# A change to a kernel

A Trainium2 kernel in Tile. Each change is traced through the code before it is run; then its result is given, and at the end why.

## The inputs

From the reference program:

~~~python
D_MODEL = 1024
BATCH = 1
SEQ = 128
DEPTH = 1
DEC_BATCH = 1
DEC_SEQ = 2048
PAST_LEN = 128
GRID_W = 64
D_MIX = D_MODEL
D_CONV = D_MIX // 2
D_MLSTM = D_MIX - D_CONV
N_HEADS = 4
HEAD_DIM = D_MLSTM // N_HEADS
N_GATES = 4 * N_HEADS
D_IN = 3 * D_CONV + 4 * D_MLSTM + N_GATES
D_FF = ((8 * D_MODEL // 3 + 127) // 128) * 128
CHUNK = 128
EPS = 1e-6
kernel_name = 'hymba_conv_mlstm_diffusion_step'
_drawn_inputs = setup_inputs
def setup_inputs(seed: int = 0) -> dict:
    key = jax.random.key(seed)
    ks = jax.random.split(key, 24)
    nrm = lambda k, shape, scale: scale * jax.random.normal(k, shape, jnp.float32)
    forget_bias = jnp.linspace(3.0, 6.0, N_HEADS)
    gate_offset = jnp.zeros((4, N_HEADS), jnp.float32).at[1].set(forget_bias).at[3].set(forget_bias)
    return {
        'x_prompt': nrm(ks[0], (BATCH, SEQ, D_MODEL), 1.0),
        'x_sample': nrm(ks[1], (DEC_BATCH, DEC_SEQ, D_MODEL), 1.0),
        'state_C': nrm(ks[2], (DEC_BATCH, DEPTH, 2, N_HEADS, HEAD_DIM, HEAD_DIM), 0.5),
        'state_n': nrm(ks[3], (DEC_BATCH, DEPTH, 2, N_HEADS, HEAD_DIM), 0.5),
        'state_m': nrm(ks[4], (DEC_BATCH, DEPTH, 2, N_HEADS), 1.0),
        'c': nrm(ks[5], (DEC_BATCH, D_MODEL), 1.0),
        'c_ctx': nrm(ks[6], (D_MODEL,), 1.0),
        'w_mod': nrm(ks[7], (DEPTH, D_MODEL, 6 * D_MODEL), D_MODEL ** -0.5),
        'b_mod': nrm(ks[8], (DEPTH, 6 * D_MODEL), 0.02),
        'norm1': 1.0 + nrm(ks[9], (DEPTH, D_MODEL), 0.02),
        'w_in': nrm(ks[10], (DEPTH, D_MODEL, D_IN), D_MODEL ** -0.5),
        'b_gate': gate_offset + nrm(ks[11], (DEPTH, 4, N_HEADS), 0.1),
        'conv_sc_w': nrm(ks[12], (DEPTH, 3, D_CONV), 3 ** -0.5),
        'conv_sc_b': nrm(ks[13], (DEPTH, D_CONV), 0.02),
        'mh_norm': 1.0 + nrm(ks[14], (DEPTH, D_MLSTM), 0.02),
        'w_out': nrm(ks[15], (DEPTH, D_MIX, D_MODEL), D_MIX ** -0.5),
        'norm2': 1.0 + nrm(ks[16], (DEPTH, D_MODEL), 0.02),
        'w_up': nrm(ks[17], (DEPTH, D_MODEL, 2 * D_FF), D_MODEL ** -0.5),
        'conv_ffn_w': nrm(ks[18], (DEPTH, 3, 2 * D_FF), 3 ** -0.5),
        'conv_ffn_b': nrm(ks[19], (DEPTH, 2 * D_FF), 0.02),
        'w_down': nrm(ks[20], (DEPTH, D_FF, D_MODEL), D_FF ** -0.5),
        'final_norm': 1.0 + nrm(ks[21], (D_MODEL,), 0.02),
    }
def setup_inputs(seed=0):
    import zlib
    import numpy as np
    out = dict(_drawn_inputs(seed))
    spreads = {}
    factors = {'state_C': 8.0,
     'state_n': 8.0,
     'state_m': 8.0,
     'conv_sc_b': 6.361,
     'mh_norm': 8.0,
     'norm2': 5.013,
     'conv_ffn_b': 6.142,
     'final_norm': 2.752}
    for name, (base, spread) in spreads.items():
        noise = np.random.default_rng([zlib.crc32(name.encode()), seed]).standard_normal(out[name].shape)
        drawn = base * np.exp(spread * noise) if base else spread * noise
        out[name] = __import__('jax').numpy.asarray(drawn.astype(out[name].dtype))
    for name, factor in factors.items():
        out[name] = (out[name] * factor).astype(out[name].dtype)
    return out
~~~

## The kernel

This version passes the check below. Parts that the changes do not touch are left out, as marked.

~~~python
from contextlib import ExitStack
from itertools import chain, count, islice
import numpy as np
import concourse.bass as bass
import concourse.tile as tile
from concourse import mybir
from concourse._compat import with_exitstack
F32 = mybir.dt.float32
F32R = mybir.dt.float32r
AF = mybir.ActivationFunctionType
ALU = mybir.AluOpType
AX = mybir.AxisListType
PSUM = bass.MemoryType.PSUM
DRAM = bass.MemoryType.DRAM
P = 128
D = 1024
KT = 8
NCH = 17
T = NCH * P
NL = 16
# ... lines 21 to 26 stand in the diff
WN = 1056
BL = [(i, min(384, T - i)) for i in range(0, T, 384)]
NU = 1088
HALF = ((0, 288, 2), (1152, 512, 1))
SW = 2304
BA = (0, 1, 2)
BB = (3, 4, 5)
def bc(ap, shape):
    return ap.to_broadcast(shape)
def chunks(b):
    t0, n = BL[b]
    return range(t0 // P, (t0 + n) // P)
def spans(t0, t1):
    return [(a, b, v) for a, b, v in ((t0, min(t1, P), 0), (max(t0, P), t1, 1)) if a < b]
@with_exitstack
def hymba_kernel(ctx: ExitStack, tc: tile.TileContext, I, O):
    nc = tc.nc
    V, S, G, PE, Q = nc.vector, nc.scalar, nc.gpsimd, nc.tensor, nc.sync
    dr = ctx.enter_context(tc.tile_pool(name="dr", bufs=1, space=DRAM))
    cst = ctx.enter_context(tc.tile_pool(name="cst", bufs=1))
    pst = ctx.enter_context(tc.tile_pool(name="pst", bufs=1, space=PSUM))
    kD = dr.tile([H, P, T], F32, name="kD")
    qD = dr.tile([H, P, T], F32, name="qD")
    oD = dr.tile([H, P, T], F32, name="oD")
    vD = dr.tile([NCH, P, H, 129], F32, name="vD")
    sD = dr.tile([2, NL, P, 2, 2, 129], F32, name="sD")
    nD = dr.tile([NCH * H, 2, 2, P], F32, name="nD")
    yD = dr.tile([KT, P, T], F32, name="yD")
    xD = dr.tile([KT, P, T], F32, name="xD")
# ... lines 56 to 61 stand in the diff
        return t
    cs = const("cs", I["cc"], [P, KT, 2])
    ident = cst.tile([P, P], F32, name="ident")
    ones = cst.tile([P, P], F32, name="ones")
    V.memset(ones, 1.0)
    mhalf = cst.tile([P, 4], F32, name="mhalf")
    V.memset(mhalf, -0.5)
    csil = cst.tile([P, KT, 2], F32, name="csil")
    S.activation(csil, cs, AF.Silu)
    modT = cst.tile([P, 48, 2], F32, name="modT")
    ab = cst.tile([P, 2, KT, 2], F32, name="ab")
    rc = cst.tile([P, NCH], F32, name="rc")
    bmod = cst.tile([P, 48], F32, name="bmod")
    nrm = cst.tile([P, 3, KT], F32, name="nrm")
    fw = cst.tile([P, 2 * FT, 4], F32, name="fw")
    ssp = ctx.enter_context(tc.tile_pool(name="ssp", bufs=2))
    def run(g, side=None, every=1):
        for i, _ in enumerate(g):
            if side and i % every == 0:
                next(side, None)
    def load_w(src, n=1024):
        st = wp.tile([P, WN], F32, name="wst", bufs=2)
        Q.dma_start(st[:, :n], src)
        wh = wp.tile([P, WN], F32R, name="wh")
        S.activation(wh[:, :n], st[:, :n], AF.Copy)
        wl = wp.tile([P, WN], F32R, name="wl")
        for a in (0, n // 2):
            G.tensor_sub(wl[:, a:a + n // 2], st[:, a:a + n // 2], wh[:, a:a + n // 2].bitcast(F32))
        return wh, wl
    def affine(n, k0, k1):
        s0 = 8 if n == 0 else 32
        V.scalar_tensor_tensor(ab[:, n, k0:k1], modT[:, s0 + k0:s0 + k1, :], 1.0,
                               bc(nrm[:, n, k0:k1, None], [P, k1 - k0, 2]), op0=ALU.add, op1=ALU.mult)
    def inv_rms(ss, n, r):
        nch = (n + P - 1) // P
        ps = pst.tile([P, 512], F32, name="st")
        for i in range(nch):
            w = min(P, n - i * P)
            PE.matmul(ps[:w, i:i + 1], ss[:, i * P:i * P + w], ones[:, 0:1], start=True, stop=True)
        for i0, i1, w in ((0, n // P, P), (n // P, nch, n % P)):
            if i0 < i1 and w:
                V.tensor_scalar(r[:w, i0:i1], ps[:w, i0:i1], 1.0 / D, EPS, op0=ALU.mult, op1=ALU.add)
                G.tensor_tensor(r[:w, i0:i1], r[:w, i0:i1], mhalf[:w, i0:i1], op=ALU.pow)
    def spread(r, n):
        ps = pst.tile([P, 512], F32, name="st")
        for i in range((n + P - 1) // P):
            w = min(P, n - i * P)
            PE.matmul(ps[:, i * P:i * P + w], bc(r[:w, i:i + 1], [w, P]), ident[:w, :w], start=True, stop=True)
        return ps
    def load_x(b, src, pool, name, bufs):
        t0, n = BL[b]
        xt = []
        for kh in range(2):
            x = pool.tile([P, 4, 384], F32, name=name, bufs=bufs)
            Q.dma_start(x[:, :, :n], src[4 * kh:4 * kh + 4, :, t0:t0 + n].rearrange("k p t -> p k t"))
            xt.append(x)
        return xt
    def rcol(b):
        t0, n = BL[b]
        return rc[:, t0 // P:(t0 + n) // P]
    def squares(b, xt):
        n = BL[b][1]
        ss = ssp.tile([P, 384], F32, name="ss")
        for k in range(KT):
            x = xt[k // 4][:, k % 4, :n]
            if k == 0:
                S.activation(ss[:, :n], x, AF.Square)
                continue
            sq = sqp.tile([P, 384], F32, name="sq")
            S.activation(sq[:, :n], x, AF.Square)
            V.tensor_add(ss[:, :n], ss[:, :n], sq[:, :n])
        return ss
    def apply(b, xt, norm):
        t0, n = BL[b]
        rb = spread(rcol(b), n)
        hH, hL = h_pair()
        sh = 0 if norm == 0 else 24
        for k in range(KT):
            x = xt[k // 4][:, k % 4]
            for a, e, v in spans(t0, t0 + n):
                a, e = a - t0, e - t0
                V.scalar_tensor_tensor(x[:, a:e], x[:, a:e], ab[:, norm, k, v:v + 1], rb[:, a:e],
                                       op0=ALU.mult, op1=ALU.mult)
                sv = modT[:, sh + k, v:v + 1]
                if k % 2 == 0:
                    S.activation(hH[:, k, a:e], x[:, a:e], AF.Identity, bias=sv)
                    V.scalar_tensor_tensor(hL[:, k, a:e], x[:, a:e], sv, hH[:, k, a:e].bitcast(F32),
                                           op0=ALU.add, op1=ALU.subtract)
                else:
                    S.activation(x[:, a:e], x[:, a:e], AF.Identity, bias=sv)
                    S.activation(hH[:, k, a:e], x[:, a:e], AF.Copy)
                    G.tensor_sub(hL[:, k, a:e], x[:, a:e], hH[:, k, a:e].bitcast(F32))
        return hH, hL
    def h_pair():
        pool = hps[next(turn) % 3]
        return [pool.tile([P, KT, 384], F32R, name=n) for n in ("hH", "hL")]
    def make_h(b, src, norm):
        return apply(b, load_x(b, src, xp, "xt", 2), norm)
    def acc_tile():
        return pas[next(accs) % len(pas)].tile([P, 512], F32, name="acc")
    def gemm(w, h, n):
        (wh, wl), (hH, hL) = w, h
        acc = acc_tile()
        for k in range(KT):
            w_h, w_l = wh[:, k * P:(k + 1) * P], wl[:, k * P:(k + 1) * P]
            PE.matmul(acc[:, :n], w_h, hH[:, k, :n], start=(k == 0), stop=False)
            PE.matmul(acc[:, :n], w_h, hL[:, k, :n], start=False, stop=False)
            PE.matmul(acc[:, :n], w_l, hH[:, k, :n], start=False, stop=(k == KT - 1))
        return acc
    ORDER = (6, 0, 1, 5, 2, 4, 3)
    def pieces(hf, q):
        t0, nb, _ = HALF[hf]
        if hf == 0:
            return (t0 + 2 * nb * q, t0 + 2 * nb * q + nb), nb, lambda kk: ((4 * q + kk) * nb, (4 * q + kk + 1) * nb)
        w = nb // 2
        return (t0 + w * q, t0 + w * q + nb), w, lambda kk: (kk * nb + q * w, kk * nb + (q + 1) * w)
    def sums(hf, pool, qs=range(2), direct=()):
        for q in qs:
            ts, w, cols_of = pieces(hf, q)
            nb = HALF[hf][1]
            h0, o = (ts[0], 0) if hf == 0 else (HALF[hf][0], ts[0] - HALF[hf][0])
            rb = pool.tile([P, 576], F32, name="rb", bufs=1)
            for i, s in enumerate(ts):
                ps = pst.tile([P, 512], F32, name="st")
# ... lines 186 to 190 left out
            for kk in range(4):
# ... lines 192 to 208 left out
                c0, c1 = cols_of(kk)
# ... lines 210 to 219 left out
    def split(hf, i, parts=range(2)):
# ... lines 221 to 230 left out
    def weights(j):
        st = fp.tile([P, 2, 1024], F32, name="st", bufs=2)
        for m in range(2):
            Q.dma_start(st[:, m], I["w_up"][m * FT + j])
        a11, a12, a21, a22 = (st[:, m, k:k + 512] for m in range(2) for k in (0, 512))
        s = fp.tile([P, 512], F32, name="s", bufs=1)
        def part(a, on_pool):
            wh = fp.tile([P, 512], F32R, name="wh", bufs=3)
            wl = fp.tile([P, 512], F32R, name="wl", bufs=3)
# ... lines 240 to 255 left out
    with ExitStack() as ph1:
        wp = ph1.enter_context(tc.tile_pool(name="wp", bufs=4))
        xp = ph1.enter_context(tc.tile_pool(name="xp", bufs=2))
        pas = [ph1.enter_context(tc.tile_pool(name="pa", bufs=2, space=PSUM))]
        sqp = ph1.enter_context(tc.tile_pool(name="sqp", bufs=2))
        rp = ph1.enter_context(tc.tile_pool(name="rp", bufs=4))
# ... lines 262 to 268 left out
        pas.append(php.enter_context(tc.tile_pool(name="pa1", bufs=2, space=PSUM)))
# ... lines 270 to 303 left out
        def heads(blocks, hs, w0, dst, func, scale, by_block=False):
            if by_block:
                ws = [load_w(I["w_in"][w0 + h]) for h in range(H)]
# ... lines 307 to 316 left out
        def shortconv(blocks, hs):
            for m in range(4):
                wc, wx, wb = (load_w(I["w_in"][o + m]) for o in (4, 8, 0))
                for b in blocks:
# ... lines 321 to 339 left out
                    V.tensor_tensor(yr[:, :n], acc[:, :n], yr[:, :n], op=ALU.mult)
                    Q.dma_start(yD[m][:, t0:t0 + n], yr[:, :n])
                    yield
        def stats(grp, sss):
            for b, ss in zip(grp, sss):
                inv_rms(ss, BL[b][1], rcol(b))
        def out_proj(grps, defer=None):
            for grp in grps:
                ys, sss = [], []
                for b in grp:
                    t0, n = BL[b]
                    yH, yL = h_pair()
                    for kh in range(2):
                        yt = xp.tile([P, 4, 384], F32, name="xt")
                        Q.dma_start(yt[:, :, :n], yD[4 * kh:4 * kh + 4, :, t0:t0 + n].rearrange("k p t -> p k t"))
                        for k in range(4):
                            S.activation(yH[:, 4 * kh + k, :n], yt[:, k, :n], AF.Copy)
                            V.tensor_sub(yL[:, 4 * kh + k, :n], yt[:, k, :n], yH[:, 4 * kh + k, :n].bitcast(F32))
                    ys.append((yH, yL))
                    sss.append(ssp.tile([P, 384], F32, name="ss"))
                def load_r(m):
                    xs_ = []
                    for b in grp:
                        t0, n = BL[b]
                        xr = rp.tile([P, 384], F32, name="row")
                        Q.dma_start(xr[:, :n], I["x"][m][:, t0:t0 + n])
                        xs_.append(xr)
                    return xs_
                ws = [load_w(I["w_out"][m]) for m in range(2)]
                nx = load_r(0)
                for m in range(KT):
                    w, xs_ = ws.pop(0), nx
                    if m + 1 < KT:
                        nx = load_r(m + 1)
                    if m + 2 < KT:
                        ws.append(load_w(I["w_out"][m + 2]))
                    for b, y, ss, xr in zip(grp, ys, sss, xs_):
                        t0, n = BL[b]
                        acc = gemm(w, y, n)
                        for a, e, v in spans(t0, t0 + n):
                            a, e = a - t0, e - t0
                            V.scalar_tensor_tensor(xr[:, a:e], acc[:, a:e], modT[:, 16 + m, v:v + 1], xr[:, a:e],
                                                   op0=ALU.mult, op1=ALU.add)
                        Q.dma_start(xD[m][:, t0:t0 + n], xr[:, :n])
                        if m == 0:
                            S.activation(ss[:, :n], xr[:, :n], AF.Square)
                        else:
                            sq = sqp.tile([P, 384], F32, name="sq")
                            S.activation(sq[:, :n], xr[:, :n], AF.Square)
                            V.tensor_add(ss[:, :n], ss[:, :n], sq[:, :n])
                        yield
                if grp is grps[-1] and defer is not None:
                    defer.append(lambda: stats(grp, sss))
# ... lines 393 to 395 left out
        with tc.tile_pool(name="start", bufs=1, side="right") as stp:
            def mod_pe(mt):
                st = stp.tile([P, 1024], F32, name="wm", bufs=5)
                Q.dma_start(st, I["w_mod"][mt])
                ps = acc_tile()
                for k in range(KT):
                    PE.matmul(ps[:, :P], st[:, k * P:(k + 1) * P], bc(csil[:, k, None, :], [P, 64, 2]),
                              start=(k == 0), stop=(k == KT - 1))
                V.tensor_scalar(modT[:, mt, :], ps[:, :2], bmod[:, mt:mt + 1], None, op0=ALU.add)
# ... lines 405 to 409 left out
            Q.dma_start(bmod, I["b_mod"])
            mod_pe(8)
            Q.dma_start(nrm, I["norms"])
            mod_pe(0)
            affine(0, 0, 1)
            Q.dma_start(ident, I["ident"])
            mods(1, 2)
            xs = {3: load_x(3, I["x"], xp, "xt", 2)}
            ss = squares(3, xs[3])
            mods(2, 4)
            ws = load_vg(0)
            inv_rms(ss, 384, rcol(3))
            mods(4, 8)
            hs[3] = apply(3, xs[3], 0)
            ws += load_vg(1)
            Q.dma_start(bgate, I["b_gate"].to_broadcast([P, 16]))
            cB = stp.tile([P, 2, 1024], F32, name="cB")
            def late():
                Q.dma_start(scw, I["conv_sc_w"])
                Q.dma_start(mhn, I["mh_norm"])
                Q.dma_start(maskN, I["maskN"])
                Q.dma_start(fw, I["conv_ffn"])
                Q.dma_start(cB.rearrange("p v f -> p (v f)"), I["cr"].to_broadcast([P, 2048]))
                S.activation(cB, cB, AF.Silu)
            def mod_dve():
                for mt in range(16, 48):
                    st = stp.tile([P, 1024], F32, name="wm", bufs=5)
                    Q.dma_start(st, I["w_modr"][mt - 16])
                    t = stp.tile([P, 2], F32, name="mt", bufs=2)
                    for v in range(2):
                        jk = pm.tile([P, 2, 512], F32, name="y")
                        V.scalar_tensor_tensor(jk.rearrange("p a b -> p (a b)"), st, 1.0, cB[:, v], op0=ALU.mult, op1=ALU.mult,
                                               accum_out=t[:, v:v + 1])
                    V.tensor_scalar(modT[:, mt, :], t, bmod[:, mt:mt + 1], None, op0=ALU.add)
                    if mt == 39:
                        affine(1, 0, KT)
                    yield
            def prep(b):
                xs[b] = load_x(b, I["x"], stp, "xs", 4)
                ss = squares(b, xs[b])
                yield
                inv_rms(ss, BL[b][1], rcol(b))
                yield
                hs[b] = apply(b, xs[b], 0)
                yield
            def first_stats():
                for b in BA:
                    ss = squares(b, load_x(b, I["x"], xp, "xt", 2))
# ... lines 458 to 465 stand in the diff
            run(heads(BB, hs, 16, kD, AF.Copy, 1.0), side, 2)
            run(heads(BB, hs, 12, qD, AF.Copy, QS), side, 2)
            run(shortconv(BB, hs), side)
            run(side)
            go = heads(BB, hs, 20, oD, AF.Sigmoid, 1.0, by_block=True)
            for b in BA:
                run(islice(go, 4))
                hs[b] = make_h(b, I["x"], 0)
        ml = phr.enter_context(tc.tile_pool(name="ml", bufs=1, side="right"))
        WG, EM, AC = range(3)
        def row_scans(ls, ir, groups, m_in, dst):
            b = gt.tile([P, P], F32, name="rb")
            a = gt.tile([P, P], F32, name="ra")
            am = gt.tile([P, P], F32, name="rm")
            e = gt.tile([P, 2], F32, name="re")
            rev = lambda t, d: t if d == 0 else t[:, ::-1]
            for d, (g0, g1) in enumerate(groups):
                V.tensor_tensor_scan(rev(b[g0:g1], d), ones[g0:g1], rev(ls[g0:g1], d), 0.0,
                                     op0=ALU.mult, op1=ALU.add)
                V.tensor_sub(a[g0:g1], ir[g0:g1], b[g0:g1])
                V.tensor_tensor_scan(rev(am[g0:g1], d), rev(a[g0:g1], d), rev(a[g0:g1], d),
                                     -3.0e38, op0=ALU.max, op1=ALU.max)
                last = P - 1 if d == 0 else 0
                V.tensor_copy(e[g0:g1, 0:1], b[g0:g1, last:last + 1])
                V.tensor_add(e[g0:g1, 1:2], b[g0:g1, last:last + 1], am[g0:g1, last:last + 1])
            m_in = yield from m_in(e)
            dec = gt.tile([P, 2], F32, name="rd")
            nl = gt.tile([P, 2], F32, name="rl")
            for d, (g0, g1) in enumerate(groups):
                last = P - 1 if d == 0 else 0
                V.tensor_scalar(am[g0:g1], am[g0:g1], m_in[g0:g1, 0:1], None, op0=ALU.max)
                V.tensor_scalar(nl[g0:g1, 0:1], am[g0:g1, last:last + 1], -1.0, None, op0=ALU.mult)
                V.tensor_add(nl[g0:g1, 1:2], e[g0:g1, 0:1], am[g0:g1, last:last + 1])
            o = gt.tile([P, 3, P], F32, name="ro")
            wi = gt.tile([P, P], F32, name="rw")
            for d, (g0, g1) in enumerate(groups):
                g = slice(g0, g1)
# ... lines 503 to 508 left out
                V.tensor_scalar(am[g], am[g], -1.0, None, op0=ALU.mult)
# ... lines 510 to 512 left out
        def gate_phase():
# ... lines 514 to 521 left out
            V.scalar_tensor_tensor(e, fc, -1.0, fc, op0=ALU.mult, op1=ALU.min)
# ... lines 523 to 525 left out
            yield
            ls = gt.tile([P, P], F32, name="ls")
            ir = gt.tile([P, P], F32, name="ir")
            for t, o in ((fc, ls), (ic, ir)):
                ps = pm.tile([P, 512], F32, name="S")
                PE.transpose(ps[:, :P], t[:, :P], ident)
                V.tensor_copy(o, ps[:, :P])
            sm0 = gt.tile([1, 8], F32, name="sm0")
            Q.dma_start(sm0, I["state_m"])
            def lat_m(e):
                yield
                ps = pm.tile([P, 512], F32, name="S")
                for i in range(2):
                    PE.matmul(ps[0:1, i * P:(i + 1) * P], e[:, i:i + 1], ident, start=True, stop=True)
# ... lines 540 to 542 left out
                for d in range(2):
                    c0 = 0 if d == 0 else NL - 1
                    V.tensor_copy(mi[:, d, c0, :], sm0[:, 4 * d:4 * d + 4])
                    for h in range(H):
                        if d == 0:
                            i_, o_ = slice(0, NL - 1), slice(1, NL)
                        else:
                            i_, o_ = slice(NL - 1, 0, -1), slice(NL - 2, None, -1)
                        V.tensor_tensor_scan(mi[:, d, o_, h], er[:, 0, d, i_, h], er[:, 1, d, i_, h],
                                             sm0[:, 4 * d + h:4 * d + h + 1], op0=ALU.add, op1=ALU.max)
                yield
                ps = pm.tile([P, 512], F32, name="S")
                PE.matmul(ps[:, 0:1], mi.rearrange("o d c h -> o (d c h)"), ones[0:1, 0:1],
# ... lines 556 to 559 left out
            o, dec, _ = yield from row_scans(ls, ir, [(0, 64), (64, 128)], lat_m, nD[H:])
            yield
            cols = ml.tile([P, 3, P], F32, name="cols")
            ps = pm.tile([P, 512], F32, name="S")
            for i in range(3):
                PE.transpose(ps[:, i * P:(i + 1) * P], o[:, i], ident)
            V.tensor_copy(cols.rearrange("p a b -> p (a b)"), ps[:, :384])
            ps = pm.tile([P, 512], F32, name="S")
            PE.matmul(ps[:, :P], bc(dec[:, 0:1], [P, P]), ident, start=True, stop=True)
# ... lines 569 to 574 left out
            def ctx_m(e):
                return zc
                yield
            for t, oo in ((fc, ls2), (ic, ir2)):
                ps = pm.tile([P, 512], F32, name="S")
                for d in range(2):
                    PE.matmul(ps[32 * d:32 * d + 4, d * P:(d + 1) * P], t[:, 128 + 4 * d:132 + 4 * d],
# ... lines 582 to 614 left out
                ps = pm.tile([P, 512], F32, name="S")
# ... lines 616 to 645 left out
        class Mix:
# ... lines 647 to 660 left out
            def first(self):
                c, hp, R = self.c, self.hp, self.R
                W = R[:, :, 0]
                psS = pm.tile([P, 512], F32, name="S")
                for h in range(2):
                    PE.matmul(psS[:, h * P:(h + 1) * P], self.k2[:, h], self.q2[:, h], start=True, stop=True)
                G.tensor_add(W, W, bc(maskN[:, None], [P, 2, 2, P]))
# ... lines 668 to 671 left out
                if c >= 0:
                    self.qs = mb.tile([P, 2, 2, P], F32, name="qs", bufs=2)
                    V.tensor_tensor(self.qs, R[:, :, 1], bc(self.q2[:, :, None, :], [P, 2, 2, P]), op=ALU.mult)
                V.tensor_tensor(W, bc(psS[:, :256].rearrange("p (h t) -> p h t", h=2)[:, :, None, :],
                                      [P, 2, 2, P]), W, op=ALU.mult)
            def second(self):
# ... lines 678 to 680 left out
                for h in range(2):
                    for d in range(2):
                        o = y[:, h, d * 129:(d + 1) * 129]
                        if c >= 0:
                            PE.matmul(o, self.qs[:, h, d], sf[:, h] if d == 0 else self.sb[:, h, 1],
                                      start=True, stop=False)
                        PE.matmul(o, self.R[:, h, 0, d], self.v2[:, h], start=c < 0, stop=True)
                if 0 <= c < NL - 1:
                    for h in range(2):
                        r = c * 4 + 2 * hp + h
                        V.scalar_tensor_tensor(sf[:, h], sf[:, h], decB[:, r:r + 1], self.sb[:, h, 0],
                                               op0=ALU.mult, op1=ALU.add)
# ... lines 693 to 695 left out
                V.scalar_tensor_tensor(den, yv[:, :, :, 128], -1.0, den, op0=ALU.mult, op1=ALU.max)
                V.reciprocal(den, den)
                hv = self.hv = mb.tile([P, 2, P], F32, name="hv", bufs=3)
                ss = mb.tile([P, 2], F32, name="hss", bufs=2)
                sj = mb.tile([P, P], F32, name="sj", bufs=2)
                for h in range(2):
                    S.activation(hv[:, h], yv[:, h, 0, :P], AF.Copy, scale=den[:, h, 0:1])
                    V.scalar_tensor_tensor(hv[:, h], yv[:, h, 1, :P], den[:, h, 1:2], hv[:, h],
                                           op0=ALU.mult, op1=ALU.add)
                    S.activation(sj, hv[:, h], AF.Square, accum_out=ss[:, h:h + 1])
                V.tensor_scalar(ss, ss, 1.0 / P, EPS, op0=ALU.mult, op1=ALU.add)
                G.tensor_tensor(ss, ss, mhalf[:, :2], op=ALU.pow)
                for h in range(2):
                    S.activation(hv[:, h], hv[:, h], AF.Copy, scale=ss[:, h:h + 1])
            def third(self):
                c, hp, o2 = self.c, self.hp, self.o2
                psT = pst.tile([P, 512], F32, name="st")
                for h in range(2):
                    PE.transpose(psT[:, h * P:(h + 1) * P], self.hv[:, h], ident)
                for h in range(2):
                    V.scalar_tensor_tensor(o2[:, h], psT[:, h * P:(h + 1) * P], mhn[:, 2 * hp + h:2 * hp + h + 1], o2[:, h],
                                           op0=ALU.mult, op1=ALU.mult)
                t0 = (c + 1) * P
                Q.dma_start(yD[4 + 2 * hp:6 + 2 * hp, :, t0:t0 + P].rearrange("h d t -> d h t"), o2)
        def weave(units, fill, extra):
            n = len(units)
            for i in range(-1, n + 3):
# ... lines 723 to 730 left out
                next(fill, None)
                if extra and i % extra == 0:
                    next(fill, None)
        run(vg(BA, hs, load_vg(0) + load_vg(1)))
        with tc.tile_pool(name="gt", bufs=1, side="right") as gt:
            gph = gate_phase()
            kh = heads(BA, hs, 16, kD, AF.Copy, 1.0)
            while True:
                try:
                    next(gph)
                except StopIteration as e:
                    cols, colc, decB = e.value
                    break
                next(kh, None)
                next(kh, None)
            run(kh)
        php.close()
        del pas[1]
        pm = phr.enter_context(tc.tile_pool(name="pm1", bufs=1, space=PSUM))
        mb = phr.enter_context(tc.tile_pool(name="mb", bufs=1, side="right"))
        sbs, sfs = [], []
        for hp in range(2):
            sb = ml.tile([P, 2, 2, 129], F32, name="sb", bufs=4)
            Q.dma_start(sb[:, :, 1, :], I["state"][:, 1, 2 * hp:2 * hp + 2, :])
            sbs.append(sb)
            sf = mb.tile([P, 2, 129], F32, name=f"sf{hp}")
            Q.dma_start(sf, I["state"][:, 0, 2 * hp:2 * hp + 2, :])
            sfs.append(sf)
        fill = chain(heads(BA, hs, 12, qD, AF.Copy, QS), heads(BA, hs, 20, oD, AF.Sigmoid, 1.0),
                     shortconv(BA, hs), out_proj(((0, 1), (2, 3))))
        weave([Sums(c, hp) for c in range(NL - 1, -2, -1) for hp in range(2)], fill, 0)
        weave([Mix(c, hp) for c in range(-1, NL) for hp in range(2)], fill, 3)
        phr.close()
        slots = {6: slot(6, "right")}
        fpool = ph2.enter_context(tc.tile_pool(name="fpool", bufs=1, side="right"))
        side = sums(0, fpool, (0,), (6,))
        run(fill, side, 2)
        run(side)
        ph0.close()
        slots[0] = slot(0, "right")
        fp = ph2.enter_context(tc.tile_pool(name="fp", bufs=1, side="right"))
        late = []
        last = out_proj(((4, 5),), late)
        run(islice(last, 1))
        for _ in sums(0, fpool, (1,), (6, 0)):
            run(islice(last, 1))
        prods = stages()
        run(islice(last, 2))
        split(0, 0, (0,))
        run(islice(last, 1))
# ... lines 781 to 787 stand in the diff
            n, r0 = NU, hf * GW
            t2 = up.tile([P, 2, NU], F32, name="tt", bufs=1)
            def tap(o, i, w):
                V.scalar_tensor_tensor(o, i, w, o, op0=ALU.mult, op1=ALU.add)
            for h, raw in ((0, ra), (1, rg)):
                mt = j + h * FT
                t = t2[:, h]
                w0, w1, w2, bb = (fw[:, mt, i:i + 1] for i in range(4))
                S.activation(t[:, :n], raw[:, r0:r0 + n], AF.Identity, bias=bb, scale=w1)
                if hf:
                    tap(t, raw[:, :n], w0)
                    yield
                    tap(t[:, :n - GW], raw[:, P:], w2)
                    yield
                else:
                    Q.dma_start(eD[mt], raw[:, n + GW - P:n + GW])
                    tap(t[:, P + GW:n], raw[:, P:n - GW], w0)
                    tap(t[:, 1:P], raw[:, :P - 1], w0)
                    yield
                    tap(t[:, P:n], raw[:, P + GW:n + GW], w2)
                    tap(t[:, :P - 1], raw[:, 1:P], w2)
                    yield
            S.activation(t2[:, 1, :n], t2[:, 1, :n], AF.Silu)
            V.tensor_mul(t2[:, 0, :n], t2[:, 0, :n], t2[:, 1, :n])
            Q.dma_start(uD[j][:, hf * n:(hf + 1) * n], t2[:, 0, :n])
        split(0, ORDER[2])
        side = sums(1, fpool)
        cv = iter(())
        while ahead:
            nxt = next(prods, None)
            if nxt:
                ahead.append(nxt)
            hf, j, i, (wh, wl) = ahead.pop(0)
            if i == 0:
                bank = {}
                raw = [up.tile([P, NU + GW], F32, name=f"raw{m}") for m in range(2)]
                _, nb, npair = HALF[hf]
                o = 0
                if hf:
                    o = P
                    for m in range(2):
                        Q.dma_start(raw[m][:, :P], eD[m * FT + j])
                cp = {}
            if late and i == 4:
                late.pop()()
# ... lines 833 to 835 left out
            for p in range(npair):
                if i in (0, 1, 5):
                    bank[kind, p] = pu.tile([P, 512], F32, name="p" + kind, bufs=3 if kind == "a" else 2)
                acc = bank[kind, p][:, :nb]
                for kk in range(4):
                    c0 = (4 * p + kk) * nb
                    rh, rl = (t[:, c0:c0 + nb] for t in slots[ORDER[i]])
                    w = slice(kk * P, (kk + 1) * P)
                    PE.matmul(acc, wh[:, w], rh, start=(kk == 0 and i in (0, 1, 5)), stop=False, skip_group_check=True)
                    PE.matmul(acc, wh[:, w], rl, start=False, stop=False, skip_group_check=True)
                    PE.matmul(acc, wl[:, w], rh, start=False, stop=(kk == 3), skip_group_check=True)
                if i < 3:
                    if p == 0:
                        cps = up.tile([P, 576], F32, name=f"c{i}")
                    cp[i, p] = cps[:, p * nb:(p + 1) * nb]
                    S.activation(cp[i, p], acc, AF.Copy)
                    continue
                m, blk, other = {3: (0, 1, 2), 4: (1, 1, 1), 5: (0, 0, 0), 6: (1, 0, None)}[i]
                dst = raw[m][:, o + (2 * p + blk) * nb:o + (2 * p + blk + 1) * nb]
                if other is None:
                    S.activation(dst, acc, AF.Copy)
                else:
                    V.tensor_add(dst, acc, cp[other, p])
            if not hf and j == FT - 1:
                split(1, ORDER[i])
            next(cv, None)
            if i == 6:
                for _ in cv:
                    pass
# ... lines 865 to 965 stand in the diff
    def tiles(w):
        n = w.shape[1] // P
        return w.reshape(KT, P, n, P).transpose(2, 1, 0, 3).reshape(n, P, KT * P)
    def cols(*a):
        return np.stack([v.reshape(-1, P).T for v in a], -1)
    w = w_in[0]
    v, g = w[:, 2560:3072], w[:, 3584:3600]
    vg = np.stack([np.concatenate([v[:, 256 * j:256 * j + 256], g[:, 8 * j:8 * j + 8]], 1) for j in range(2)])
    t = np.arange(P)
    f = t[:, None] <= t[None, :]
    b = t[:, None] >= t[None, :]
    return {
        "x": np.concatenate([x_prompt[0], x_sample[0]]).T.reshape(KT, P, T),
        "cc": np.stack([c_ctx, c[0]], -1).reshape(KT, P, 2).transpose(1, 0, 2),
        "ident": np.eye(P, dtype=np.float32),
        "maskN": np.where(np.stack([f, b], 1), 0.0, NEG).astype(np.float32),
        "b_mod": b_mod[0].reshape(48, P).T,
        "norms": np.stack([norm1[0], norm2[0], final_norm]).reshape(3, KT, P).transpose(2, 0, 1),
        "cr": np.concatenate([c_ctx, c[0]])[None],
        "w_mod": tiles(w_mod[0])[:16],
# ... lines 986 to 996 left out
        "w_down": w_down[0].reshape(FT, P, KT, P).transpose(2, 1, 0, 3).reshape(KT, P, FT * P),
        "conv_ffn": cols(*conv_ffn_w[0], conv_ffn_b[0]),
    }
def kernel(**inputs):
# ... lines 1001 to 1007 left out
    outs = {k: nc.dram_tensor(f"out_{k}", s, F32, kind="ExternalOutput").ap() for k, s in _SHAPES.items()}
    with tile.TileContext(nc) as tc:
        hymba_kernel(tc, ins, outs)
# ... lines 1011 to 1020 left out
~~~

## The check

Each version is built for the chip and then run in the instruction-level simulator with its race detector on. The run must end, and the outputs must be finite and agree with the reference within bounds. A version can fail by a data race, a semaphore race, a deadlock, NaN or inf, wrong values, a read of memory that it has not written, or a refusal by the build. The simulator fills memory that was never written with NaN and refuses most reads of bytes that still belong to an earlier tile. Tile gives a tile its slot at its first write; tiles of one tag take their slots in the order in which the code first writes them, while other ready work may be reordered; a deadlock over slots is found when the kernel is built.

## Change 1, to the kernel above

~~~diff
--- before.py
+++ after.py
@@ -21,6 +21,8 @@
 H = 4
 GW = 64
 FT = 22
+KH = FT // 2
+NB = 272
 EPS = 1e-6
 QS = 128 ** -0.5
 NEG = -1.0e30
@@ -56,6 +58,7 @@
     eD = dr.tile([2 * FT, P, P], F32, name="eD")
     tDs = [dr.tile([7, P, 8 * nb * np_ // 2], F32, name=f"tD{i}") for i, (_, nb, np_) in enumerate(HALF)]
     uD = dr.tile([FT, P, T], F32, name="uD")
+    wsD = dr.tile([4, 4, P, KH * P], F32, name="wsD")
     def const(name, src, shape, pool=cst):
         t = pool.tile(shape, F32, name=name)
         Q.dma_start(t, src)
@@ -458,8 +461,26 @@
                     yield
                     inv_rms(ss, BL[b][1], rcol(b))
                     yield
+            def down_sums():
+                n = KH * P // 2
+                for m in range(4):
+                    for q in range(2):
+                        t = []
+                        for mm, o in ((m + 4, n * 2), (m + 4, 0), (m, 0), (m, n * 2)):
+                            x = stp.tile([P, 1024], F32, name="wm", bufs=5)
+                            Q.dma_start(x[:, :n], I["w_down"][mm][:, o + q * n:o + (q + 1) * n])
+                            t.append(x[:, :n])
+                        yield
+                        a22, a21, a11, a12 = t
+                        V.tensor_add(a22, a21, a22)
+                        V.tensor_sub(a21, a11, a21)
+                        V.tensor_sub(a11, a22, a11)
+                        V.tensor_sub(a12, a12, a11)
+                        yield
+                        for i, x in enumerate((a22, a11, a21, a12)):
+                            Q.dma_start(wsD[i, m][:, q * n:(q + 1) * n], x)
             late()
-            side = chain(first_stats(), mod_dve())
+            side = chain(first_stats(), mod_dve(), down_sums())
             run(vg((3,), hs, ws), prep(4))
             run(vg((4,), hs, ws), prep(5))
             run(vg((5,), hs, ws))
@@ -781,7 +802,8 @@
         ahead = [next(prods) for _ in range(2)]
         run(last)
     with ph2:
-        up = ctx.enter_context(tc.tile_pool(name="up", bufs=1))
+        phu = ctx.enter_context(ExitStack())
+        up = phu.enter_context(tc.tile_pool(name="up", bufs=1))
         pu = ph2.enter_context(tc.tile_pool(name="pu", bufs=2, space=PSUM))
         slots.update({i: slot(i, "left") for i in ORDER[2:]})
         def conv(hf, j, ra, rg):
@@ -865,101 +887,157 @@
                 cv = conv(hf, j, *raw)
                 if not hf:
                     next(side, None)
-    GR = [(0, 436), (436, 436), (872, 436), (1308, 434), (1742, 434)]
-    NG = 436
+    CK = ((0, 4), (4, 8), (8, KH))
+    PN = 2 * NB
     with ExitStack() as ph3:
-        dq = ph3.enter_context(tc.tile_pool(name="dq", bufs=2, side="right"))
-        du = ph3.enter_context(tc.tile_pool(name="du", bufs=8, side="right"))
-        pools = {}
-        for j0 in range(0, FT, 4):
-            pool = ph3.enter_context(tc.tile_pool(name=f"du{j0}", bufs=1))
-            for j in range(j0, min(j0 + 4, FT)):
-                pools[j] = pool
-        dp = ph3.enter_context(tc.tile_pool(name="dp", bufs=2))
-        pd = ph3.enter_context(tc.tile_pool(name="pd", bufs=4, space=PSUM))
-        def load_u(j, t0, n):
-            f = du.tile([P, NG], F32, name="us")
-            Q.dma_start(f[:, :n], uD[j][:, t0:t0 + n])
-            uh = pools[j].tile([P, NG], F32R, name=f"uh{j}")
-            ul = pools[j].tile([P, NG], F32R, name=f"ul{j}")
-            S.activation(uh[:, :n], f[:, :n], AF.Copy)
-            V.tensor_sub(ul[:, :n], f[:, :n], uh[:, :n].bitcast(F32))
-            return uh, ul
-        def load_d(m):
+        dw = ph3.enter_context(tc.tile_pool(name="dw", bufs=6, side="right"))
+        db = ph3.enter_context(tc.tile_pool(name="db", bufs=3, side="right"))
+        pd = ph3.enter_context(tc.tile_pool(name="pd", bufs=6, space=PSUM))
+        def weights_d(i, m):
+            n = KH * P
+            w = [I["w_down"][m][:, :n], wsD[0, m], wsD[1, m], I["w_down"][m + 4][:, n:], I["w_down"][m][:, n:],
+                 wsD[2, m], wsD[3, m]][i]
             ws = []
-            n = FT * P // 2
-            for q in range(2):
-                st = dq.tile([P, n], F32, name="st")
-                Q.dma_start(st, I["w_down"][m][:, q * n:(q + 1) * n])
-                wh = dq.tile([P, n], F32R, name="wh")
-                wl = dq.tile([P, n], F32R, name="wl")
-                S.activation(wh, st, AF.Copy)
-                for e, a, b in ((G, 0, 704), (V, 704, n)):
-                    e.tensor_sub(wl[:, a:b], st[:, a:b], wh[:, a:b].bitcast(F32))
+            for a, e in ((0, 6 * P), (6 * P, n)):
+                st = dw.tile([P, 6 * P], F32, name="st", bufs=2)
+                Q.dma_start(st[:, :e - a], w[:, a:e])
+                wh = dw.tile([P, 6 * P], F32R, name="wh")
+                wl = dw.tile([P, 6 * P], F32R, name="wl")
+                S.activation(wh[:, :e - a], st[:, :e - a], AF.Copy)
+                V.tensor_sub(wl[:, :e - a], st[:, :e - a], wh[:, :e - a].bitcast(F32))
                 ws.append((wh, wl))
             return ws
-        def finish(t0, outs, ss, a, e):
+        cur = {}
+        def fetch(t, g, p, c, j, half):
+            a, e = CK[c]
+            t0 = (2 * g + p) * PN + half * NB
+            x = t[:, :(e - a) * NB]
+            Q.dma_start(x.rearrange("p (j t) -> p j t", t=NB),
+                        uD[j * KH + a:j * KH + e, :, t0:t0 + NB].rearrange("j p t -> p j t"))
+            return x
+        def form(g, i, p, c):
+            def raw(j, half):
+                return fetch(db.tile([P, 4 * NB], F32, name="us", bufs=2), g, p, c, j, half)
+            def fresh(j, half):
+                cur[p, c] = fetch(db.tile([P, (CK[c][1] - CK[c][0]) * NB], F32, name=f"cur{p}{c}", bufs=1),
+                                  g, p, c, j, half)
+                return cur[p, c]
+            if i == 0:
+                return fresh(0, 0)
+            if i == 4:
+                return raw(1, 0)
+            if i == 6:
+                return raw(1, 1)
+            x = fresh(1, 1) if i == 5 else cur[p, c]
+            y = raw(*((0, 1), (1, 1), (1, 0), None, (0, 1))[i - 1])
+            V.tensor_sub(x, *((x, y) if i == 5 else (y, x)))
+            return x
+        def parts(x, c):
+            n = (CK[c][1] - CK[c][0]) * NB
+            bh, bl = (db.tile([P, n], F32R, name=f"{k}{c}") for k in ("bh", "bl"))
+            S.activation(bh, x, AF.Copy)
+            V.tensor_sub(bl, x, bh.bitcast(F32))
+            return bh, bl
+        nb = [[parts(form(0, 0, p, c), c) for c in range(3)] for p in range(2)]
+        nw = weights_d(0, 0)
+        run(cv)
+        phu.close()
+        dp = ph3.enter_context(tc.tile_pool(name="dp", bufs=2))
+        outs, ss = {}, {}
+        def close(g, m, p, half, n=1):
+            t0, c0, w = (2 * g + p) * PN, half * NB, n * NB
+            t = outs[m, p][:, c0:c0 + w]
+            x = dp.tile([P, PN], F32, name="xr", bufs=2)
+            Q.dma_start(x[:, :w], xD[m][:, t0 + c0:t0 + c0 + w])
+            for a, e, v in spans(t0 + c0, t0 + c0 + w):
+                a, e = a - t0 - c0, e - t0 - c0
+                V.scalar_tensor_tensor(t[:, a:e], t[:, a:e], modT[:, 40 + m, v:v + 1], x[:, a:e],
+                                       op0=ALU.mult, op1=ALU.add)
+            for h in range(half, half + n):
+                if (p, h) not in ss:
+                    ss[p, h] = dp.tile([P, NB], F32, name=f"ss{p}{h}", bufs=1)
+                    S.activation(ss[p, h], outs[m, p][:, h * NB:(h + 1) * NB], AF.Square)
+                    n, c0, half, w = n - 1, c0 + NB, half + 1, w - NB
+            if n:
+                sq = dp.tile([P, PN], F32, name="sq", bufs=1)
+                S.activation(sq[:, :w], outs[m, p][:, c0:c0 + w], AF.Square)
+                for h in range(half, half + n):
+                    V.tensor_add(ss[p, h], ss[p, h], sq[:, (h - half) * NB:(h - half + 1) * NB])
+        def finish(g, p, half):
+            t0 = (2 * g + p) * PN + half * NB
             r = dp.tile([P, 4], F32, name="fr")
-            inv_rms(ss[:, a:e], e - a, r)
-            rb = spread(r, e - a)
+            inv_rms(ss.pop((p, half)), NB, r)
+            rb = spread(r, NB)
             for m in range(KT):
-                q = outs[m][:, a:e]
-                V.scalar_tensor_tensor(q, q, nrm[:, 2, m:m + 1], rb[:, :e - a], op0=ALU.mult, op1=ALU.mult)
-                Q.dma_start(O["y"][m][:, t0 + a:t0 + e], q)
-        due = None
-        w = load_d(0)
-        us = [load_u(j, *GR[0]) for j in range(4)]
-        run(cv)
-        us += [load_u(j, *GR[0]) for j in range(4, FT)]
-        for g, (t0, n) in enumerate(GR):
-            outs, ss, nus = [], dp.tile([P, NG], F32, name="ss"), []
-            for m in range(KT):
-                ot = dp.tile([P, NG], F32, name="ot", bufs=10)
-                Q.dma_start(ot[:, :n], xD[m][:, t0:t0 + n])
-                last = g == len(GR) - 1
-                nw = load_d((m + 1) % KT) if not last or m < KT - 1 else None
-                def products(acc, j, a, e):
-                    wh, wl = w[j // 11]
-                    c = slice((j % 11) * P, (j % 11 + 1) * P)
-                    uh, ul = us[j]
-                    PE.matmul(acc[:, :e - a], wh[:, c], uh[:, a:e], start=(j == 0), stop=False)
-                    PE.matmul(acc[:, :e - a], wh[:, c], ul[:, a:e], start=False, stop=False)
-                    PE.matmul(acc[:, :e - a], wl[:, c], uh[:, a:e], start=False, stop=(j == FT - 1))
-                def close(acc, a, e):
-                    for s0, s1, v in spans(t0 + a, t0 + e):
-                        s0, s1 = s0 - t0, s1 - t0
-                        V.scalar_tensor_tensor(ot[:, s0:s1], acc[:, s0 - a:s1 - a], modT[:, 40 + m, v:v + 1],
-                                               ot[:, s0:s1], op0=ALU.mult, op1=ALU.add)
-                    if m == 0:
-                        S.activation(ss[:, a:e], ot[:, a:e], AF.Square)
+                q = outs[m, p][:, half * NB:(half + 1) * NB]
+                V.scalar_tensor_tensor(q, q, nrm[:, 2, m:m + 1], rb[:, :NB], op0=ALU.mult, op1=ALU.mult)
+                Q.dma_start(O["y"][m][:, t0:t0 + NB], q)
+                yield
+        def blocks(m, p):
+            return [outs[mm, p][:, h * NB:(h + 1) * NB] for mm in (m, m + 4) for h in range(2)]
+        SEQ = ((0, 0), (0, 1), (1, 0), (1, 1), (2, 0), (3, 0), (2, 1), (3, 1))
+        after = iter(())
+        for g in range(2):
+            for i in range(7):
+                ws, bs = {0: nw}, nb
+                nxt = (g, i + 1) if i < 6 else (g + 1, 0) if g == 0 else None
+                nb, pend = [[], []], []
+                done = []
+                for k, (m, p) in enumerate(SEQ):
+                    if k in (0, 2, 4):
+                        ws[m + 1] = weights_d(i, m + 1)
+                    if nxt and k == 6:
+                        nw = weights_d(nxt[1], 0)
+                    if nxt and k < 3:
+                        nb[0].append(parts(form(*nxt, 0, k), k))
+                    if nxt and (k in (3, 4, 5)):
+                        if nxt[1] not in (4, 6):
+                            pend.append(form(*nxt, 1, k - 3))
+                    acc = pd.tile([P, 512], F32, name="d")[:, :NB]
+                    for kk in range(KH):
+                        wh, wl = ws[m][kk // 6]
+                        c = slice(kk % 6 * P, (kk % 6 + 1) * P)
+                        uh, ul = (t[:, kk % 4 * NB:(kk % 4 + 1) * NB] for t in bs[p][kk // 4])
+                        PE.matmul(acc, wh[:, c], uh, start=(kk == 0), stop=False)
+                        PE.matmul(acc, wh[:, c], ul, start=False, stop=False)
+                        PE.matmul(acc, wl[:, c], uh, start=False, stop=(kk == KH - 1))
+                    if i == 0:
+                        outs[m, p] = dp.tile([P, PN], F32, name="top", bufs=10)
+                        S.activation(outs[m, p][:, :NB], acc, AF.Copy)
+                    elif i == 1:
+                        S.activation(outs[m, p][:, NB:], acc, AF.Copy)
                     else:
-                        sq = dp.tile([P, NG], F32, name="sq")
-                        S.activation(sq[:, a:e], ot[:, a:e], AF.Square)
-                        V.tensor_add(ss[:, a:e], ss[:, a:e], sq[:, a:e])
-                outs.append(ot)
-                acc = pd.tile([P, 512], F32, name="d")
-                if last and m == KT - 1:
-                    h = 256
-                    for j in range(FT):
-                        products(acc, j, 0, h)
-                    close(acc, 0, h)
-                    acc = pd.tile([P, 512], F32, name="d")
-                    for j in range(FT):
-                        products(acc, j, h, n)
-                        if j == 10:
-                            finish(t0, outs, ss, 0, h)
-                    close(acc, h, n)
-                    finish(t0, outs, ss, h, n)
-                    break
-                for j in range(FT):
-                    products(acc, j, 0, n)
-                    if m == KT - 1:
-                        nus.append(load_u(j, *GR[g + 1]))
-                close(acc, 0, n)
-                w = nw
-                if m == 0 and due:
-                    finish(*due)
-            us, due = nus, (t0, outs, ss, 0, n)
+                        if i == 2:
+                            outs[m + 4, p] = dp.tile([P, PN], F32, name="bot", bufs=9)
+                        x, y, z, v = blocks(m, p)
+                        if i == 2:
+                            V.tensor_add(z, x, acc)
+                            V.tensor_add(y, y, z)
+                        elif i == 3:
+                            V.tensor_add(z, z, acc)
+                        elif i == 4:
+                            V.tensor_add(x, x, acc)
+                            close(g, m, p, 0)
+                        elif i == 5:
+                            V.tensor_add(z, z, acc)
+                            V.tensor_add(v, y, acc)
+                            close(g, m + 4, p, 0, 2)
+                        else:
+                            V.tensor_add(y, y, acc)
+                            close(g, m, p, 1)
+                    if nxt and k >= 5:
+                        if nxt[1] in (4, 6):
+                            nb[1].append(parts(form(*nxt, 1, k - 5), k - 5))
+                        else:
+                            nb[1].append(parts(pend.pop(0), k - 5))
+                    next(after, None)
+                    next(after, None)
+                run(after)
+                if i == 5:
+                    after = chain(finish(g, 0, 0), finish(g, 1, 0))
+                if i == 6:
+                    after = chain(finish(g, 0, 1), finish(g, 1, 1))
+        run(after)
 _SHAPES = {"y": (KT, P, T), "s": (P, H, 2, 129), "m": (2, H)}
 def _layout(x_prompt, x_sample, state_C, state_n, state_m, c, c_ctx, w_mod, b_mod, norm1, w_in, b_gate,
             conv_sc_w, conv_sc_b, mh_norm, w_out, norm2, w_up, conv_ffn_w, conv_ffn_b, w_down, final_norm):
~~~

### Trace

1. Hunks in order.
 - Constants KH=11, NB=272.
 - DRAM tile wsD [4,4,128,1408].
 - `down_sums` is added to the phase-1 side chain (tag "wm", 5 slots, writes wsD).
 - `up` moves to its own stack `phu`, closed later.
 - The down projection becomes a seven-product scheme: pools dw, db and pd, functions weights_d, fetch, form, parts, close and finish, tags "top" (10), "bot" (9) and ss{p}{h}, and the generator `after`.

2. Weight sums. n=704, so `t` holds A22 (offset 1408 of row m+4), A21, A11, A12. The four DVE lines give S1=A21+A22, S3=A11-A21, S2=S1-A11, S4=A12-S2. The store order (a22, a11, a21, a12) makes wsD[0..3] = S1, S2, S3, S4. With "wm", four tiles are live out of five, and 704 columns fit in 1024. All 8 (m,q) trips are drained by `run(side)` inside the pool, and the last DMAs are emitted before StopIteration. Closed.

3. Operand pairing. `weights_d` lists A11, S1, S2, A22, A12, S3, S4. `form` gives:
 - i=0: B11
 - i=1: B12-B11=T1
 - i=2: B22-T1=T2
 - i=3: B21-T2
 - i=4: B21
 - i=5: B22-B12
 - i=6: B22

 The combinations are:
 - z=P(0)+P(2)=U2, and y=P(1)+U2.
 - At i=3, z gains A22(B21-T2).
 - At i=4, x=C11.
 - At i=5, z=C21 and v=y+P=C22.
 - At i=6, y=C12.

 The algebra closes. T=2176=4·544, so columns are covered exactly. Each add reads only one PSUM tensor.

4. Slots in db and dw. bh/bl have 3 slots per c. Two sets are current, and `parts` for p=0 of the next i takes the third at k<3. The p=1 set is made at k>=5, after the matmuls of k=5, which are the last with p=0 in SEQ, so bs[0] is free. dw holds three weight sets. Set m=3 (k=4) needs set 0 (last used at k=1), and the next i's set (k=6) needs set 1 (last used at k=3). cur has one slot. `fresh` at i=5 follows the `parts` of i=3, and the raw forms leave cur alone. No cycle here.

5. Space after `phu.close()`.
 - dw: 6144 + 2·18432 = 43008.
 - db: 8704 + 23936 + 71808 = 104448.
 - dp: 4352 + 4352 + 2176 + 64 + 21760 + 19584 = 52288.
 - Sum 199744. The printed cst tiles plus ssp (3072) add under 6 KiB, about 205.6 KB against about 212,800.

 That leaves about 7 KB. While `up` is open, dp is absent, and up is 8704+9216+6912=24832, which is smaller than dp. PSUM: pd takes 6 banks and pst 1, within 8. Nothing printed overflows.

6. The first fetch precedes `run(cv)`. Does it read unfinished uD? It reads j 0..10 and t 0..543 at most, which were written by conv with hf=0. The pending cv is the last hf=1 block, columns 1088 and up. Closed.

7. `close`. With n=1 at i=4, m=0: ss[p,0] is created, n becomes 0 and the add is skipped, correctly. At i=5, the call is `close(g, m + 4, p, 0, 2)`. For m=0, h=0 is already in ss (from i=4) and h=1 is not. The branch squares block 1 into ss[p,1], then `n, c0, half, w = n - 1, c0 + NB, half + 1, w - NB` gives n=1, c0=272, half=1, w=272. Then `if n:` squares columns 272..543 again and adds them to ss[p,1]. Row block 4 is therefore counted twice in ss[p,1] and never reaches ss[p,0]. The shift assumes that the new block is the first one. With eight row blocks of similar energy, the inverse rms is off by about 6% in every column. This is a wrong-value fault on every schedule. It stays finite, and it is visible only in the final comparison.

8. `finish` and its lazy lookup. After i=6 of g=0, the line `after = chain(finish(g, 0, 1), finish(g, 1, 1))` only creates generators. Their bodies use `q = outs[m, p][:, half * NB:(half + 1) * NB]` when stepped. Which tile does outs hold by then?

9. Trip g=1, i=0, k=0, (m,p)=(0,0). `outs[m, p] = dp.tile([P, PN], F32, name="top", bufs=10)` replaces outs[0,0], and `S.activation(outs[m, p][:, :NB], acc, AF.Copy)` writes only columns 0..271. Then the first `next(after, None)` starts finish(0,0,1): inv_rms on ss[0,1], spread, and for m=0, q = outs[0,0][:, 272:544]. That is the new tile, whose right half is written only at i=1. `V.scalar_tensor_tensor(q, q, ...)` reads it. Nothing in program order wrote those bytes under this tile.

10. Middle and last trips. The second step at k=0 uses outs[1,0], still the g=0 tile, because (1,0) is replaced at k=2. k=1..3 finish m=2..7 of p=0 with old tiles. At k=4, finish(0,1,1) begins: outs[0,1] was replaced at k=1 and outs[1,1] at k=3, so both reads hit new right halves. k=5 onwards uses m=2,3 of p=1, before k=6 and k=7 replace them, and then the m+4 tiles, which are replaced only at i=2. So three reads are bad: (0,0), (0,1) and (1,1).

11. What lies under the first bad read? g=0 wrote eight "top" tiles, so the new outs[0,0] is the ninth of ten slots. With 10 slots it either takes a slot not used by this tag before or one that an old top tile held. dp was opened after `phu.close()`, over left-side SBUF that earlier phases may have used. The bytes are then never-written NaN or still belong to an earlier tile, and the latter read is refused. Either case is a read before any write of those bytes under this tile.

12. Could a slot deadlock come earlier, at the build? The 11th top tile, at k=2, needs an old tile released. Old (0,0) has no reader left, since its finish went to the wrong tile. Old (0,1) and (1,1) are likewise unread, old (1,0) is finished at k=0 and old (2,0) at k=1. The 13th to 16th tiles therefore find slots released by earlier instructions. "bot" has nine slots with eight live, and the two `next(after, None)` in each trip k of i=0 step through their readers before i=2. No cycle.

13. Does the half-0 `finish` share the lookup fault? It is set after i=5 and stepped during i=6 of the same g, when outs is unchanged. Its tiles are right, and its ss is wrong by step 7. For g=1 the last `run(after)` sees unchanged tiles.

14. Ranking. Two faults are certain. The norm sums are wrong (step 7), but that shows only when outputs are compared. In the second column group, `finish` reads right halves of new "top" tiles before any write (step 9), and this is met during the run. Because the region was used by earlier tiles, a refused read is likely. Forecast: the run fails on a read of unwritten or foreign tile bytes.

Verdict before the run: it reads memory that it has not written, or goes out of bounds (chance of passing: 2 in 100).

### Result

The version read memory that it had not written, or went out of bounds.

~~~text
RuntimeError: Attempt to read data for sbuf tensor top_23229 (id: 2716) accessed memory that's potentially conflicting with
  - raw1_20133 (line 845, id: 2301)
~~~

## Trying a fix

Step 9 found it: `top_23229` is the reading tile, new in column group 1; `raw1_20133` is a closed `up` tile whose bytes lie beneath, the foreign-byte case of step 11. `finish` must get the tiles of its own group. Step 7's norm sums are mended too.

~~~diff
--- before.py
+++ after.py
@@ -958,11 +958,9 @@
                     ss[p, h] = dp.tile([P, NB], F32, name=f"ss{p}{h}", bufs=1)
                     S.activation(ss[p, h], outs[m, p][:, h * NB:(h + 1) * NB], AF.Square)
-                    n, c0, half, w = n - 1, c0 + NB, half + 1, w - NB
-            if n:
+                    continue
                 sq = dp.tile([P, PN], F32, name="sq", bufs=1)
-                S.activation(sq[:, :w], outs[m, p][:, c0:c0 + w], AF.Square)
-                for h in range(half, half + n):
-                    V.tensor_add(ss[p, h], ss[p, h], sq[:, (h - half) * NB:(h - half + 1) * NB])
-        def finish(g, p, half):
+                S.activation(sq[:, :NB], outs[m, p][:, h * NB:(h + 1) * NB], AF.Square)
+                V.tensor_add(ss[p, h], ss[p, h], sq[:, :NB])
+        def finish(g, p, half, outs):
             t0 = (2 * g + p) * PN + half * NB
             r = dp.tile([P, 4], F32, name="fr")
@@ -1035,7 +1033,7 @@
                 run(after)
                 if i == 5:
-                    after = chain(finish(g, 0, 0), finish(g, 1, 0))
+                    after = chain(finish(g, 0, 0, dict(outs)), finish(g, 1, 0, dict(outs)))
                 if i == 6:
-                    after = chain(finish(g, 0, 1), finish(g, 1, 1))
+                    after = chain(finish(g, 0, 1, dict(outs)), finish(g, 1, 1, dict(outs)))
         run(after)
 _SHAPES = {"y": (KT, P, T), "s": (P, H, 2, 129), "m": (2, H)}
~~~

`dict(outs)` is evaluated when each generator is made, so later replacements cannot reach it, and every block enters its own norm sum once. Old "top" tiles now live longer: slots 9 and 10 serve k=0 and 1, four releases by k=1 serve k=2 to 5, and two at k=4 serve k=6 and 7. Space is unchanged. A slot order stricter than a free pool, or rounding in the seven-product sums, remains the risk. Chance of passing: 83 in 100.

The patched version passed the check.

The pass bears out the late lookup of `outs` as the fault that stopped the run; the patched version was not run on a chip. The patch cures it and makes step 7's sums right, though no run tested the `close` hunk alone. It gives up the single Square over both column blocks. Old "top" tiles stay live longer. By the code, calling `run(after)` before i=0 of g=1 would also cure the late lookup (not run), but `finish` would then no longer be interleaved with the products of the next group.

## Why change 1 failed

The deciding rule is Python's: a generator's arguments are evaluated when it is made, while names in its body are looked up when it is stepped. `outs` is one dict whose entries the next group replaces, so passing it as an argument without the copy would not do. That the replaced entries are read follows from the code, and the message agrees with it. Before the change, `due` held each group's own `outs` list, which `finish(*due)` received as an argument.

A chip would be harmed: by the code, stale bytes would be scaled and stored into `O["y"]` in place of the real rows (not run).

The trace in hindsight. Step 9 decided it, with the late dict lookup of step 8. Step 6 is false in "t 0..543 at most": p=1 with half 0 reads t 544..815, so the reads reach 815. Its conclusion stands, since the pending hf=1 conv writes from column 1088. Step 11 left open whether the new tile lies on an old top slot; the message shows bytes from outside that tag. Step 5 ranked no failure of space, and the message confirms that the build got through. Step 7 is a second fault by the code, which no run showed by itself: the run stopped before the comparison. The patched version does not have it, because each block in `close` either starts its sum and continues, or is squared and added.

To carry over. When a generator is created in one loop trip and stepped in the next, check which dict entries its body looks up at that time, and whether the next trip has already replaced them. If it has, give the generator the old entries themselves or a copy of the dict, or drain it before they are replaced.
